# Three-branch attention block with gated merge, feed-forward layer and final norm

A Trainium2 kernel in raw Bass, and a series of changes to it. Each change is traced through the code, then its result is given.

SP streams weight chunks into four `raw` slots; ACT rounds each unit to `w_hi` and DVE forms the remainder `w_lo`, both four units ahead of PE, which multiplies unit by unit into pairs of `acc` banks. The input `x` is first transposed on PE through `acc` and split into `hT_hi` and `hT_lo`, then eleven projection blocks, four gate passes, an output projection and the feed-forward layer follow. Sixteen attention items (fox, diff, swa) run in steps placed by `STEP_AT` between the weight units, each step divided into `part_a` and `part_b` on PE, ACT and DVE. Counting semaphores order everything: `raw_landed`, `hi_ready`, `lo_ready` and `unit_used` for weights, `turned` counts for transposes, and the `at_` semaphores for attention.

## The inputs

The reference program's inputs, by name, type and shape:

~~~text
x: float32 [1, 256, 2048]
w_in: float32 [1, 2048, 5126]
b_forget: float32 [1, 6]
lambda_q1: float32 [1, 64]
lambda_k1: float32 [1, 64]
lambda_q2: float32 [1, 64]
lambda_k2: float32 [1, 64]
diff_subln_g: float32 [1, 128]
swa_sinks: float32 [1, 6]
rel_bias_table: float32 [32, 10]
w_branch_fox: float32 [1, 768, 2048]
w_branch_diff: float32 [1, 512, 2048]
w_branch_swa: float32 [1, 768, 2048]
w_gate: float32 [1, 2048, 6144]
b_gate: float32 [1, 6144]
w_out: float32 [1, 2048, 2048]
norm_mix_g: float32 [1, 2048]
norm_ffn_g: float32 [1, 2048]
w_ffn_gate: float32 [1, 2048, 5632]
w_ffn_up: float32 [1, 2048, 5632]
w_ffn_down: float32 [1, 5632, 2048]
norm_final_g: float32 [2048]
~~~

## The kernel

This version passes the check below. Parts that the changes do not touch are left out, as marked.

~~~python
from contextlib import ExitStack
import numpy as np
import concourse.bass as bass
from concourse import mybir
F32 = mybir.dt.float32
F32R = mybir.dt.float32r
ALU = mybir.AluOpType
ACT = mybir.ActivationFunctionType
AX = mybir.AxisListType
P = 128
SEQ = 256
HALVES = SEQ // P
D = 2048
EPS = 1e-6
NEG = -1e30
HD = 128
FOX, DIFF, SWA, SWA_KV = 6, 4, 6, 2
FOX_Q, FOX_K, FOX_V, FOX_F = 0, FOX * HD, 2 * FOX * HD, 3 * FOX * HD
DIFF_Q = FOX_F + FOX
DIFF_K, DIFF_V = DIFF_Q + DIFF * HD, DIFF_Q + 2 * DIFF * HD
SWA_Q = DIFF_Q + 3 * DIFF * HD
SWA_K = SWA_Q + SWA * HD
SWA_V = SWA_K + SWA_KV * HD
IN_W = SWA_V + SWA_KV * HD
LAM_INIT = 0.8 - 0.6 * 1.0
CHUNK = 64
BUCKETS, MAX_DIST = 32, 128
REL_HEADS = DIFF + SWA
RELS = 3 * P - 1
PWS = [DIFF_Q // 5] * 6 + [470] * 4
PWS += [IN_W - sum(PWS)]
PB = len(PWS)
PCOL = [sum(PWS[:b]) for b in range(PB)]
REST = IN_W - DIFF_Q
CB = 512
NCB = D // CB
BRANCHES = 3
D_FF = 5632
FB = D_FF // CB
GATE_PAIR, BRANCH_PAIR = (0, 1, 0), (1, 0, 1)
PROJ_PAIR, INPUT_PAIR = (1, 0), (1, 0, 2, 3)
KT = D // P
BU = KT // 2
U_GATE = PB * BU
GATE_UNITS = (BRANCHES + 1) * BU
U_OUT = U_GATE + NCB * GATE_UNITS
U_FFN = U_OUT + NCB * BU
FFN_UNITS = 3 * BU
U_FFN1 = U_FFN + 2 * BU
U_TAIL = U_FFN1 + (FB - 1) * FFN_UNITS
UNITS = U_TAIL + BU
RING = 4
RAW = 4
BRANCH_K = (FOX, DIFF, SWA)
BRANCH_UNITS = [(b, k) for b in range(BRANCHES) for k in range(0, BRANCH_K[b], 2)]
TURN_M = NCB
TURN_X = 2 * NCB
TURN_A = 3 * NCB
NITEMS = FOX + DIFF + SWA
NMAPS = FOX + 2 * DIFF + SWA
STEP_AT = [47, 50, 53, 56, 59, 62, 74, 77, 80, 83, 90, 93, 96, 99, 102, 105, 108, 111]
BIAS_AT, FORGET_AT = 40, 40
class At:
    def __init__(self, i, j=None, stride=0):
        self.i, self.j, self.stride = i, j, stride
    def plus(self, k):
        return At(self.i + k, self.j, self.stride)
    def count(self, per=1, times=1, plus=0):
        base = times * (self.i // per) + plus
        return base if self.j is None else self.j * (times * self.stride // per) + base
class Lin:
    def __init__(self, base, j=None, step=0):
        self.base, self.j, self.step = base, j, step
    def plus(self, k):
        v = self.base + k
        return v if self.j is None else self.j * self.step + v
# ... lines 77 to 89 left out
def build(nc, x_d, w_in, b_forget, lq1, lk1, lq2, lk2, subln_g, sinks, rel_table, w_fox, w_diff, w_swa,
          w_gate, b_gate, w_out, mix_g, ffn_g, w_fg, w_fu, w_fd, final_g, consts, onehot, out_d):
    scratch = nc.dram_tensor("rel_rows", (REL_HEADS, RELS), F32, kind="Internal").ap()
    items = attention_items()
    with ExitStack() as ctx:
        def sb(name, shape, dt=F32, where=ctx):
            return where.enter_context(nc.sbuf_tensor(name, shape, dt))
        def sem(name):
            return ctx.enter_context(nc.semaphore(name))
# ... lines 99 to 114 left out
        with ExitStack() as late:
# ... lines 116 to 120 left out
            merged = sb("merged", [P, HALVES, CB], where=late)
        with ExitStack() as last:
            silu = sb("silu", [P, HALVES, CB], where=last)
            hidden = sb("hidden", [P, HALVES, CB], where=last)
            sq_junk = sb("sq_junk", [P, 2, CB], where=last)
            fin_g = sb("fin_g", [P, D], where=last)
        x = xbuf[:, :].rearrange("p (h d) -> p h d", h=HALVES)
        def two_maps(k):
            return 0 <= k < NITEMS and len(items[k][6]) == 2
        def proj(h, c, n=P):
            if isinstance(c, int) and c >= DIFF_Q:
                return proj_rest[:, h, c - DIFF_Q:c - DIFF_Q + n]
            return proj_fox[:, h, bass.ds(c, n)]
        anti = cst[:, 0:128]
        neg_tri = cst[:, 128:640].rearrange("p (t q) -> p t q", t=2)
# ... lines 136 to 162 left out
        acc = [[ctx.enter_context(nc.psum_tensor(f"acc{p}{h}", [P, CB], F32)) for h in range(HALVES)]
               for p in range(4)]
        x_landed = [sem(f"x_landed{n}") for n in range(NCB)]
        x_again = sem("x_again")
        ident_landed = sem("ident_landed")
        small_landed = sem("small_landed")
        prep_landed = sem("prep_landed")
        gains_turned, gains_ready = sem("gains_turned"), sem("gains_ready")
        rows_ready, rows_stored, flipped_landed = sem("rows_ready"), sem("rows_stored"), sem("flipped_landed")
        head_landed = sem("head_landed")
        raw_landed = [sem(f"raw_landed{i}") for i in range(RAW)]
        bias_landed = [sem(f"bias_landed{b}") for b in range(BRANCHES)]
        hi_ready, lo_ready, unit_used = sem("hi_ready"), sem("lo_ready"), sem("unit_used")
        turned, turned_hi, turned_lo = sem("turned"), sem("turned_hi"), sem("turned_lo")
        proj_act, proj_dve = sem("proj_act"), sem("proj_dve")
        squared, var_ready, root_ready, rstd_ready = (sem(n) for n in ("squared", "var_ready", "root_ready", "rstd_ready"))
        vec_made, bt_turned, bt_ready = sem("vec_made"), sem("bt_turned"), sem("bt_ready")
        z_saved, gate_ready, branch_read, merge_step, m_ready = (
            sem(n) for n in ("z_saved", "gate_ready", "branch_read", "merge_step", "m_ready"))
        x_added, silu_ready, hidden_ready = (
            sem(n) for n in ("x_added", "silu_ready", "hidden_ready"))
# ... lines 184 to 192 left out
        block = ctx.enter_context(nc.Block())
        def k_tiles(w):
            return w[0, :, :].rearrange("(t p) n -> p t n", p=P)
        @block.sync
        def _(sp):
            xv = x_d[0, :, :].rearrange("(h p) d -> p h d", p=P)
            def chunk(u, w, k, cols_, width=CB, part=None):
                slot = (u.i // 2) % RAW
                if u.i // 2 >= RAW and not (part and part[0]):
                    sp.wait_ge(lo_ready, u.count(plus=2 - 2 * RAW))
                first, tiles = part or (0, 4)
                sp.dma_start(raw[:, slot, first:first + tiles, 0:width], k_tiles(w)[:, k:k + tiles, cols_])\
                    .then_inc(raw_landed[slot], 32 * tiles // 4)
            def load_proj(u, col, width):
                for c in range(4):
                    chunk(u.plus(2 * c), w_in, 4 * c, bass.ds(col, width), width)
            sp.dma_start(ident[:, :], consts[:, 0:P]).then_inc(ident_landed, 16)
            for n in range(NCB):
                sp.dma_start(x[:, :, n * CB:(n + 1) * CB], xv[:, :, n * CB:(n + 1) * CB]).then_inc(x_landed[n], 16)
                if n == 0:
                    for k, landed, by in ((0, head_landed, 16), (2, raw_landed[0], 32)):
                        sp.dma_start(raw[:, 0, k:k + 2, 0:PWS[0]], k_tiles(w_in)[:, k:k + 2, 0:PWS[0]])\
                            .then_inc(landed, by)
                if n == 3:
                    chunk(At(2), w_in, 4, bass.ds(0, PWS[0]), PWS[0])
            for c in (2, 3):
                chunk(At(2 * c), w_in, 4 * c, bass.ds(0, PWS[0]), PWS[0])
            with sp.Fori(0, 5) as j:
                load_proj(At(BU, j, BU), j * PWS[0] + PWS[0], PWS[0])
            with sp.Fori(0, 4) as j:
                load_proj(At(6 * BU, j, BU), j * PWS[6] + PCOL[6], PWS[6])
            load_proj(At(10 * BU), PCOL[10], PWS[10])
            def load_gates(u, n, first):
                for b in range(BRANCHES):
                    for c in range(4):
                        chunk(u.plus(BU * b + 2 * c), w_gate, 4 * c, bass.ds(n * CB + b * D, CB))
                    if not first:
                        sp.wait_ge(z_saved, Lin(2 * (b + 1) - 2 * BRANCHES, n, 2 * BRANCHES).plus(0))
                    elif b == 0:
                        sp.wait_ge(at_lo, FOX)
                    bg = b_gate[0:1, bass.ds(n * CB + b * D, CB)].broadcast_to([P, CB])
                    sp.dma_start(gbias[:, b, :], bg).then_inc(bias_landed[b], 16)
                tiles = [(w, k) for w, kt in zip((w_fox, w_diff, w_swa), BRANCH_K) for k in range(0, kt, 2)]
                for c in range(4):
# ... lines 237 to 243 left out
            load_gates(At(U_GATE), 0, True)
            sp.wait_ge(at_lo, NITEMS)
            for n in range(NCB):
                sp.dma_start(x[:, :, n * CB:(n + 1) * CB], xv[:, :, n * CB:(n + 1) * CB]).then_inc(x_again, 16)
            with sp.Fori(1, NCB) as n:
                load_gates(At(U_GATE, n, GATE_UNITS), n, False)
# ... lines 250 to 255 left out
            def load_down(u, f):
                for c in range(NCB):
                    slot = (u.i // 2 + c) % RAW
                    sp.wait_ge(lo_ready, u.count(plus=2 * c + 2 - 2 * RAW))
                    src = w_fd[0, bass.ds(f * CB, CB), :].rearrange("(t p) n -> p t n", p=P)
                    sp.dma_start(raw[:, slot, :, :], src[:, :, c * CB:(c + 1) * CB]).then_inc(raw_landed[slot], 32)
            load_ffn(At(U_FFN), w_fg, 0)
            load_ffn(At(U_FFN + BU), w_fu, 0)
# ... lines 264 to 271 left out
            for n in range(NCB):
                sp.wait_ge(out_ready, HALVES * (n + 1))
                sp.dma_start(ov[:, :, n * CB:(n + 1) * CB], x[:, :, n * CB:(n + 1) * CB]).then_inc(out_stored, 16)
            sp.wait_ge(out_stored, 16 * NCB)
        @block.gpsimd
        def _(pool):
# ... lines 278 to 280 left out
            pool.dma_start(tab, rel_table).then_inc(prep_landed, 16)
            pool.dma_start(cst[:, :], consts[:, P:P + 1408]).then_inc(small_landed, 16)
            pool.dma_start(bforget, b_forget.broadcast_to([P, FOX])).then_inc(small_landed, 16)
            pool.dma_start(sink_c, sinks.broadcast_to([P, SWA])).then_inc(small_landed, 16)
# ... lines 285 to 291 left out
            pool.dma_start(flipped.rearrange("p (h k) -> p h k", h=REL_HEADS),
                           bass.AP(scratch.tensor, 0, [[1, P], [RELS, REL_HEADS], [1, SEQ]])).then_inc(flipped_landed, 16)
        SMALL = 16 * 8
        @block.tensor
        def _(pe):
            def unit(u, pair, xh, xl, kts, first, last_, width=CB, at_kt=None):
                s = u.i % RING
                pe.wait_ge(hi_ready, u.count(plus=1))
# ... lines 300 to 309 left out
                mm.then_inc(unit_used, 1)
            def turn(src, pair):
                for kt in range(4):
                    for h in range(HALVES):
                        at = (kt % 2) * SEQ + h * P
                        mm = nc.tensor.transpose(acc[pair][kt // 2][:, at:at + P], src[:, h, kt * P:(kt + 1) * P],
                                                 ident[:, :])
                    if kt % 2:
                        mm.then_inc(turned, 1)
            pe.wait_ge(ident_landed, 48)
            nc.tensor.transpose(acc[3][1][:, 0:2 * KT], gain_rows, ident[0:2 * KT, 0:2 * KT]).then_inc(gains_turned, 1)
            for n in range(NCB):
                pe.wait_ge(x_landed[n], 16)
                if n == 3:
                    pe.wait_ge(gains_ready, 1)
                turn(x[:, :, n * CB:(n + 1) * CB], INPUT_PAIR[n])
            def proj_block(u, pair, width, at_unit=None, first=False):
                if not first:
                    pe.wait_ge(hi_ready, u.count(plus=1 - RING))
                    pe.wait_ge(lo_ready, u.count(plus=1 - RING))
                for i in range(BU):
                    if first:
                        pe.wait_ge(turned_lo, max(i + 1, 2))
                    unit(u.plus(i), pair, hT_hi, hT_lo, (2 * i, 2 * i + 1), i == 0, i == BU - 1, width)
                    if at_unit:
                        at_unit(u.i + i)
# ... lines 336 to 348 left out
            def scores(k, i):
                kind, head, _, _, _, _, maps = items[k]
                m, t, o = maps[i], qkT[k % 2], acc[2][1]
                pe.wait_ge(at_Tev, k + 1)
                if m:
                    pe.wait_ge(at_max, m)
                else:
                    pe.wait_ge(negc_ready, 1)
                r = slice(64 * i, 64 * i + 64) if kind == "diff" else slice(0, P)
                fox = kind == "fox"
                nc.tensor.matmul(o[:, 0:P], t[r, 0:P], t[r, SEQ:SEQ + P], start=True, stop=not fox)
                if fox:
                    l0 = lf[:, 0, head:head + 1].broadcast_to([P, P])
                    l1 = lf[:, 1, head:head + 1].broadcast_to([P, P])
                    nc.tensor.matmul(o[:, 0:P], l0, neg_tri[:, 0, 0:P], start=False, stop=True)
                mm = nc.tensor.matmul(o[:, P:3 * P], t[r, P:2 * P], t[r, SEQ:2 * SEQ], start=True, stop=not fox)
                if fox:
                    nc.tensor.matmul(o[:, P:3 * P], l0, neg_tri[:, 0, :], start=False, stop=False)
                    mm = nc.tensor.matmul(o[:, 2 * P:3 * P], l1, neg_tri[:, 1, P:2 * P], start=False, stop=True)
                mm.then_inc(at_S, 1)
            def part_a(s):
                if 0 <= s - 3 < NITEMS and items[s - 3][0] == "diff":
                    k = s - 3
                    pe.wait_ge(y_ready, k - FOX + 1)
                    pe.wait_ge(at_PTev, k + 2)
                    for h in range(HALVES):
                        mm = nc.tensor.transpose(acc[3][0][:, h * P:(h + 1) * P], ytok[k % 2][:, h * P:(h + 1) * P],
                                                 ident[:, :])
                    mm.then_inc(y_turned, 1)
                if s < NITEMS:
                    _, _, qc, kc, _, _, _ = items[s]
                    if s:
                        pe.wait_ge(at_Tev, s)
                    saved = {"fox": 5, "diff": 9, "swa": PB}[items[s][0]]
                    pe.wait_ge(proj_act, saved)
                    pe.wait_ge(proj_dve, saved)
                    for i, c in enumerate((qc, kc)):
                        for h in range(HALVES):
                            at = i * SEQ + h * P
                            mm = nc.tensor.transpose(acc[2][0][:, at:at + P], proj(h, c), ident[:, :])
                    mm.then_inc(at_T, 1)
                if two_maps(s - 1):
                    scores(s - 1, 1)
                if 0 <= s - 2 < NITEMS:
                    k = s - 2
                    kind, _, _, _, vc, _, _ = items[k]
                    pe.wait_ge(at_PTev, k + 1)
                    if k and items[k - 1][0] == "diff":
                        pe.wait_ge(y_ready, k - FOX)
                    elif k:
                        pe.wait_ge(at_lo, k)
                    o, t = acc[3][1], pT[k % 2]
                    v0, v1 = proj(0, vc), proj(1, vc)
                    if kind == "diff":
                        nc.tensor.matmul(o[:, 0:P], t[:, 0:P], v0, start=True, stop=True)
                        nc.tensor.matmul(o[:, P:2 * P], t[:, P:2 * P], v0, start=True, stop=False)
                        mm = nc.tensor.matmul(o[:, P:2 * P], t[:, 2 * P:3 * P], v1, start=False, stop=True)
                    else:
                        nc.tensor.matmul(o[:, 0:2 * P], v0, t[:, 0:2 * P], start=True, stop=False)
                        mm = nc.tensor.matmul(o[:, P:2 * P], v1, t[:, 2 * P:3 * P], start=False, stop=True)
                    mm.then_inc(at_PV, 1)
            def part_b(s):
                if s < NITEMS:
                    scores(s, 0)
                if not two_maps(s - 1):
                    turn_probabilities(s - 1)
            def turn_probabilities(k):
                if 0 <= k < NITEMS:
                    pe.wait_ge(at_norm, k + 1)
                    if k:
                        pe.wait_ge(at_PTev, k)
                    if k >= 2 and items[k - 2][0] == "diff":
                        pe.wait_ge(at_lo, k - 1)
                    p = sc[k % 2][0]
                    for i in range(3):
                        mm = nc.tensor.transpose(acc[3][0][:, i * P:(i + 1) * P], p[:, i * P:(i + 1) * P], ident[:, :])
                    mm.then_inc(at_PT, 1)
            def attention(u):
                if u == BIAS_AT:
                    pe.wait_ge(flipped_landed, 16)
                    pe.wait_ge(small_landed, SMALL)
                    flip_bias(range(4))
                if u == BIAS_AT + 3:
                    pe.wait_ge(bt_ready, 4)
                    flip_bias((4,))
                if u == FORGET_AT + 5:
                    forget_sums()
                if u in STEP_AT:
                    part_a(STEP_AT.index(u))
                if u - 1 in STEP_AT:
                    part_b(STEP_AT.index(u - 1))
                if u - 2 in STEP_AT and two_maps(STEP_AT.index(u - 2) - 1):
                    turn_probabilities(STEP_AT.index(u - 2) - 1)
            proj_block(At(0), PROJ_PAIR[0], PWS[0], first=True)
            pe.wait_ge(prep_landed, 32)
            nc.tensor.matmul(acc[2][0][0:REL_HEADS, 0:RELS], tab, oh, start=True, stop=True).then_inc(vec_made, 1)
            with pe.Fori(0, 2) as j:
                proj_block(At(BU, j, 2 * BU), PROJ_PAIR[1], PWS[0])
                proj_block(At(2 * BU, j, 2 * BU), PROJ_PAIR[0], PWS[0])
            for b in range(5, PB):
                proj_block(At(b * BU), PROJ_PAIR[b % 2], PWS[b], attention)
            def gates(u, n, first):
                nth = Lin(0, n, 2 * BRANCHES) if not first else Lin(0)
                for b in range(BRANCHES):
# ... lines 453 to 455 left out
                    elif b < 2:
                        pe.wait_ge(branch_read, nth.plus(2 * (b + 2) - 2 * BRANCHES))
                    else:
                        pe.wait_ge(z_saved, nth.plus(2))
                    for i in range(BU):
                        unit(u.plus(b * BU + i), GATE_PAIR[b], hT_hi, hT_lo, (2 * i, 2 * i + 1), i == 0, i == BU - 1)
                        if b == 0 and i == 1 and not first:
                            pe.wait_ge(m_ready, Lin(0, n, 2).plus(0))
                            pe.wait_ge(turned_lo, Lin(2 * TURN_M - 2, n, 2).plus(0))
                            turn(merged, 3)
                        if first:
                            attention(u.i + b * BU + i)
                for i, (b, k) in enumerate(BRANCH_UNITS):
                    if k == 0:
                        if b == 2:
                            pe.wait_ge(branch_read, nth.plus(2))
                        else:
                            pe.wait_ge(z_saved, nth.plus(2 * (b + 2)))
                        base = sum(BRANCH_K[:b])
                        if first:
                            pe.wait_ge(at_lo, (FOX, FOX + DIFF, NITEMS)[b])
                    unit(u.plus(BRANCHES * BU + i), BRANCH_PAIR[b], yT_hi, yT_lo, (base + k, base + k + 1), k == 0,
                         k + 2 == BRANCH_K[b])
            gates(At(U_GATE), 0, True)
            with pe.Fori(1, NCB) as n:
                gates(At(U_GATE, n, GATE_UNITS), n, False)
            for n in range(NCB):
                if n < 2:
                    pe.wait_ge(branch_read, 2 * BRANCHES * (NCB - 1) + (4, 6)[n])
                else:
                    pe.wait_ge(x_added, HALVES * (n - 1))
                for i in range(BU):
                    if n == 0 and i in (0, 6):
                        pe.wait_ge(turned_lo, 2 * TURN_X - (2 if i == 0 else 0))
                    unit(At(U_OUT + n * BU + i), n % 2, mT_hi, mT_lo, (2 * i, 2 * i + 1), i == 0, i == BU - 1)
# ... lines 491 to 497 left out
            def down(u, added):
                for c, pair in enumerate((2, 1, 2, 3)):
                    if c == 2:
                        pe.wait_ge(x_added, added.plus(2))
                    for i in range(2):
                        unit(u.plus(2 * c + i), pair, yT_hi, yT_lo, (2 * i, 2 * i + 1), i == 0, i == 1)
# ... lines 504 to 524 left out
            with pe.Fori(0, FB - 1) as j:
# ... lines 526 to 535 left out
                up_or_gate(u.plus(2 * BU), 1)
            added = Lin(HALVES * NCB * FB)
            turn_hidden(2 * FB, added)
            pe.wait_ge(turned_lo, 2 * TURN_A + 2 * FB)
            down(At(U_TAIL), added)
        @block.scalar
        def _(act):
            def split(u, width=CB, halves=False):
                s, r = u.i % RING, (u.i // 2) % RAW
                if halves and u.i == 0:
                    act.wait_ge(head_landed, 16)
                elif halves or u.i % 2 == 0:
                    act.wait_ge(raw_landed[r], u.count(2 * RAW, 32, 32))
                if u.i >= RING:
                    act.wait_ge(unit_used, u.count(plus=1 - RING))
                half = 2 * (u.i % 2)
                nc.scalar.activation(w_hi[:, s, :, 0:width], raw[:, r, half:half + 2, 0:width], ACT.Copy)\
                    .then_inc(hi_ready, 1)
            def turn_hi(seen, pair, dst, gain=None):
                for b in range(2):
                    act.wait_ge(turned, seen.plus(b + 1))
                    if gain is None:
                        op = nc.scalar.activation(dst(2 * b, 2), acc[pair][b][:, :].rearrange("p (k t) -> p k t", k=2),
                                                  ACT.Copy)
                    else:
                        for k in range(2):
                            op = nc.scalar.activation(dst(2 * b + k, 1)[:, 0, :], acc[pair][b][:, k * SEQ:(k + 1) * SEQ],
                                                      ACT.Copy, scale=gain(2 * b + k))
                    op.then_inc(turned_hi, 1)
            def hT_at(n):
                return lambda kt, m: hT_hi[:, 4 * n + kt:4 * n + kt + m, :]
            def gain(row, n):
                return lambda kt: gcol[:, row, 4 * n + kt:4 * n + kt + 1]
            def square(k, n):
                for h in range(HALVES):
                    if k or h:
                        act.wait_ge(squared, HALVES * k + h)
                    nc.scalar.activation(squares_to[h], x[:, h, n * CB:(n + 1) * CB], ACT.Square,
                                         accum_out=ss[:, h * NCB + n:h * NCB + n + 1]).then_inc(squared, 1)
            def root(k):
                act.wait_ge(var_ready, k + 1)
                nc.scalar.activation(lnv, var, ACT.Ln).then_inc(act_step, 1)
                steps[0] += 1
                act.wait_ge(act_step, steps[0])
                nc.scalar.activation(rst, lnv, ACT.Exp, scale=-0.5).then_inc(root_ready, 1)
            for i, g in enumerate((mix_g, ffn_g)):
                act.dma_start(gain_rows[i * KT:(i + 1) * KT, :], g[0, :].rearrange("(t p) -> t p", p=P))\
                    .then_inc(ident_landed, 16)
            act.preload_act_table_set("natural_log_exp_and_others")
            steps = [0]
            squares_to = [proj(h, IN_W - CB, CB) for h in range(HALVES)]
            act.wait_ge(gains_ready, 1)
            for n in range(NCB):
                turn_hi(Lin(2 * n), INPUT_PAIR[n], hT_at(n), gain(0, n))
                if n < 2:
                    split(At(2 * n), PWS[0], halves=n == 0)
                    split(At(2 * n + 1), PWS[0], halves=n == 0)
            def first_block(i):
                if i < NCB:
                    square(i, i)
                if i == 6:
                    act.wait_ge(lam_dots, 2)
                    nc.scalar.activation(lame, lam2, ACT.Exp).then_inc(lam_exps, 1)
                    root(0)
            def proj_ticks(u, col, width, then=None, after=None):
                for i in range(BU):
                    split(u.plus(i + RING), (width, then or width)[i // 4])
                    if after:
                        after(u.i + i)
                act.wait_ge(unit_used, u.count(plus=BU))
                act.wait_ge(rstd_ready, 1)
                nc.scalar.activation(proj(0, col, width), acc[PROJ_PAIR[(u.i // BU) % 2]][0][:, 0:width], ACT.Copy,
                                     scale=rst[:, 0:1]).then_inc(proj_act, 1)
            def forget_logs():
                act.wait_ge(zf_ready, 1)
                nc.scalar.activation(absz, zf, ACT.Abs).then_inc(act_step, 1)
                act.wait_ge(act_step, steps[0] + 1)
                nc.scalar.activation(ez, absz, ACT.Exp, scale=-1.0).then_inc(act_step, 1)
                act.wait_ge(act_step, steps[0] + 2)
                nc.scalar.activation(absz, ez, ACT.Ln, bias=1.0).then_inc(ez_ready, 1)
                steps[0] += 2
            def exps(k, i):
                kind, head, _, _, _, _, maps = items[k]
                m, t = maps[i], sc[k % 2][i]
                act.wait_ge(at_max, m + 1)
                for h, (a, b) in enumerate(((0, P), (P, 3 * P))):
                    op = nc.scalar.activation(t[:, a:b], t[:, a:b], ACT.Exp, bias=nmax[:, 2 * m + h:2 * m + h + 1],
                                              accum_out=sums[:, 2 * m + h:2 * m + h + 1])
                if kind == "swa":
                    op = nc.scalar.activation(sink_e[:, 2 * head:2 * head + 2], nmax[:, 2 * m:2 * m + 2], ACT.Exp,
                                              bias=sink_c[:, head:head + 1])
                op.then_inc(at_exp, 1)
            def part_a(s):
                if 0 <= s - 3 < NITEMS and items[s - 3][0] == "diff":
                    act.wait_ge(y_turned, s - 3 - FOX + 1)
                    nc.scalar.activation(yT_hi[:, items[s - 3][5], :], acc[3][0][:, 0:SEQ], ACT.Copy,
                                         scale=sub_g).then_inc(at_hi, 1)
                if s < NITEMS:
                    kind = items[s][0]
                    act.wait_ge(at_T, s + 1)
                    if s == 0:
                        act.wait_ge(bt_ready, 5)
                    if s >= 2:
                        act.wait_ge(at_S, items[s - 2][6][-1] + 1)
                    scale = float((HD // 2 if kind == "diff" else HD) ** -0.5)
                    nc.scalar.activation(qkT[s % 2][:, 0:SEQ], acc[2][0][:, 0:SEQ], ACT.Copy, scale=scale)
                    nc.scalar.activation(qkT[s % 2][:, SEQ:], acc[2][0][:, SEQ:], ACT.Copy).then_inc(at_Tev, 1)
                if two_maps(s - 1):
                    exps(s - 1, 1)
                if 0 <= s - 2 < NITEMS:
                    k = s - 2
                    act.wait_ge(at_PV, k + 1)
                    o = acc[3][1]
                    if items[k][0] == "diff":
                        for h in range(HALVES):
                            if k > FOX or h:
                                act.wait_ge(y_squared, 2 * (k - FOX) + h)
                            nc.scalar.activation(junk_a, o[:, h * P:(h + 1) * P], ACT.Square, accum_out=ysq[:, h:h + 1])\
                                .then_inc(y_squared, 1)
                    else:
                        nc.scalar.activation(yT_hi[:, items[k][5], :], o[:, 0:SEQ], ACT.Copy).then_inc(at_hi, 1)
            def part_b(s):
                if 0 <= s - 2 < NITEMS and items[s - 2][0] == "diff":
                    act.wait_ge(y_var, s - 2 - FOX + 1)
                    nc.scalar.activation(yln, yvar, ACT.Ln).then_inc(act_step, 1)
                    steps[0] += 1
                    act.wait_ge(act_step, steps[0])
                    nc.scalar.activation(yr, yln, ACT.Exp, scale=-0.5).then_inc(y_root, 1)
                if not two_maps(s - 1):
                    save_probabilities(s - 1)
                if s < NITEMS:
                    exps(s, 0)
            def save_probabilities(k):
                if 0 <= k < NITEMS:
                    act.wait_ge(at_PT, k + 1)
                    if k >= 2:
                        act.wait_ge(at_PV, k - 1)
                    nc.scalar.activation(pT[k % 2], acc[3][0][:, 0:3 * P], ACT.Copy).then_inc(at_PTev, 1)
            def attention(u):
                if u == FORGET_AT + 1:
                    forget_logs()
                if u in STEP_AT:
                    part_a(STEP_AT.index(u))
                if u - 1 in STEP_AT:
                    part_b(STEP_AT.index(u - 1))
                if u - 2 in STEP_AT and two_maps(STEP_AT.index(u - 2) - 1):
                    save_probabilities(STEP_AT.index(u - 2) - 1)
            proj_ticks(At(0), 0, PWS[0], after=first_block)
            with act.Fori(0, 2) as j:
                proj_ticks(At(BU, j, 2 * BU), j * (2 * PWS[0]) + PWS[0], PWS[0])
                proj_ticks(At(2 * BU, j, 2 * BU), j * (2 * PWS[0]) + 2 * PWS[0], PWS[0])
            for b in range(5, PB):
                proj_ticks(At(b * BU), PCOL[b], PWS[b], (PWS + [CB])[b + 1], attention)
            def gate_ticks(u, n, first):
                nth = Lin(0) if first else Lin(0, n, 2 * BRANCHES)
                for i in range(GATE_UNITS):
                    split(u.plus(i + RING))
                    if first:
                        attention(u.i + i)
                    if i == 2 and not first:
                        turn_hi(Lin(2 * TURN_M - 2, n, 2), 3, lambda kt, m: mT_hi[:, bass.ds(4 * n - 4 + kt, m), :])
                    if i % BU == BU - 1 and i < BRANCHES * BU:
                        b = i // BU
                        for g in (range(BRANCHES) if b == BRANCHES - 1 else ()) if first else (b,):
                            act.wait_ge(z_saved, nth.plus(2 * (g + 1)))
                            nc.scalar.activation(gate[:, g, :, :], gate[:, g, :, :], ACT.Sigmoid).then_inc(gate_ready, 1)
            gate_ticks(At(U_GATE), 0, True)
            with act.Fori(1, NCB) as n:
                gate_ticks(At(U_GATE, n, GATE_UNITS), n, False)
            squares_to = [sq_junk[:, h, :] for h in range(HALVES)]
            for n in range(NCB):
                for i in range(BU):
                    split(At(U_OUT + n * BU + i + RING))
                    if i == 2 and n == 0:
                        turn_hi(Lin(2 * TURN_X - 2), 3, lambda kt, m: mT_hi[:, 4 * NCB - 4 + kt:4 * NCB - 4 + kt + m, :])
# ... lines 711 to 746 left out
        def _(dve):
            steps = [0]
            def link(op):
                steps[0] += 1
                op.then_inc(dve_step, 1)
                dve.wait_ge(dve_step, steps[0])
            def split(u, width=CB):
                s, r = u.i % RING, (u.i // 2) % RAW
                half = 2 * (u.i % 2)
                dve.wait_ge(hi_ready, u.count(plus=1))
                nc.vector.tensor_tensor(w_lo[:, s, :, 0:width], raw[:, r, half:half + 2, 0:width],
                                        w_hi[:, s, :, 0:width].bitcast(F32), ALU.subtract).then_inc(lo_ready, 1)
            def turn_lo(seen, pair, dst, hi, gain=None):
                for b in range(2):
                    dve.wait_ge(turned_hi, seen.plus(b + 1))
# ... lines 762 to 771 left out
            def at_of(t, n):
                return lambda kt, m: t[:, 4 * n + kt:4 * n + kt + m, :]
            def gain(row, n):
                return lambda kt: gcol[:, row, 4 * n + kt:4 * n + kt + 1]
            def newton(r, v, t):
# ... lines 777 to 796 left out
            def first_block(i):
                if i == 5:
                    dve.wait_ge(small_landed, SMALL)
                    link(nc.vector.tensor_tensor(lamv[:, 0, :], lamv[:, 0, :], lamv[:, 1, :], ALU.mult))
                    link(nc.vector.tensor_tensor(lamv[:, 2, :], lamv[:, 2, :], lamv[:, 3, :], ALU.mult))
                    nc.vector.reduce_sum(lam2[:, 0:1], lamv[:, 0, :], AX.X).then_inc(lam_dots, 1)
                    nc.vector.reduce_sum(lam2[:, 1:2], lamv[:, 2, :], AX.X).then_inc(lam_dots, 1)
                    variance(0)
                if i == 7:
                    dve.wait_ge(lam_exps, 1)
                    link(nc.vector.tensor_tensor(neglam, lame[:, 1:2], lame[:, 0:1], ALU.subtract))
                    link(nc.vector.tensor_scalar(neglam, neglam, -LAM_INIT, None, ALU.add))
                    link(nc.vector.tensor_scalar(sub_g, sub_g, 1.0 - LAM_INIT, None, ALU.mult))
                    rstd(0)
            def proj_ticks(u, col, width, then=None, after=None):
                for i in range(BU):
                    split(u.plus(i + RING), (width, then or width)[i // 4])
                    if after:
                        after(u.i + i)
                dve.wait_ge(unit_used, u.count(plus=BU))
                dve.wait_ge(rstd_ready, 1)
                nc.vector.tensor_scalar(proj(1, col, width), acc[PROJ_PAIR[(u.i // BU) % 2]][1][:, 0:width],
                                        rst[:, 1:2], None, ALU.mult).then_inc(proj_dve, 1)
# ... lines 820 to 835 left out
            def forget_logs():
                dve.wait_ge(ez_ready, 1)
                link(nc.vector.tensor_scalar(zf, zf, 0.0, None, ALU.min))
                nc.vector.tensor_tensor(logf, zf, absz, ALU.subtract).then_inc(logf_ready, 1)
# ... lines 840 to 894 left out
            def part_a(s):
                if 0 <= s - 3 < NITEMS and items[s - 3][0] == "diff":
                    k = s - 3
                    dve.wait_ge(at_hi, k + 1)
                    nc.vector.scalar_tensor_tensor(out=yT_lo[:, items[k][5], :], in0=acc[3][0][:, 0:SEQ], scalar=sub_g,
                                                   in1=yT_hi[:, items[k][5], :].bitcast(F32), op0=ALU.mult,
                                                   op1=ALU.subtract).then_inc(at_lo, 1)
                if two_maps(s - 1):
                    maxima(s - 1, 1)
                if 0 <= s - 1 < NITEMS:
                    normed(s - 1)
                if 0 <= s - 2 < NITEMS:
                    k = s - 2
                    if items[k][0] == "diff":
                        dve.wait_ge(y_squared, 2 * (k - FOX) + 2)
                        nc.vector.tensor_scalar(yvar, ysq, 1.0 / HD, EPS, ALU.mult, ALU.add).then_inc(y_var, 1)
                    else:
                        dve.wait_ge(at_hi, k + 1)
                        nc.vector.tensor_tensor(yT_lo[:, items[k][5], :], acc[3][1][:, 0:SEQ],
                                                yT_hi[:, items[k][5], :].bitcast(F32), ALU.subtract).then_inc(at_lo, 1)
            def part_b(s):
                if s < NITEMS:
                    maxima(s, 0)
                if 0 <= s - 2 < NITEMS and items[s - 2][0] == "diff":
                    k = s - 2
                    dve.wait_ge(y_root, k - FOX + 1)
                    link(newton(yr, yvar, yt))
                    for h in range(HALVES):
                        op = nc.vector.tensor_scalar(ytok[k % 2][:, h * P:(h + 1) * P], acc[3][1][:, h * P:(h + 1) * P],
                                                     yr[:, h:h + 1], None, ALU.mult)
                    op.then_inc(y_ready, 1)
# ... lines 926 to 948 left out
            def gate_ticks(u, n, first):
                nth = Lin(0) if first else Lin(0, n, 2 * BRANCHES)
                step4 = Lin(0) if first else Lin(0, n, 4)
                nth3 = Lin(0) if first else Lin(0, n, BRANCHES)
                for i in range(GATE_UNITS):
                    split(u.plus(i + RING))
                    if first:
                        attention(u.i + i)
                    if i == 2 and not first:
                        turn_lo(Lin(2 * TURN_M - 2, n, 2), 3, lambda kt, m: mT_lo[:, bass.ds(4 * n - 4 + kt, m), :],
                                lambda kt, m: mT_hi[:, bass.ds(4 * n - 4 + kt, m), :])
                    if i % BU == BU - 1 and i < BRANCHES * BU:
                        b = i // BU
                        dve.wait_ge(unit_used, u.count(plus=i + 1))
                        dve.wait_ge(bias_landed[b], 16 if first else n * 16 + 16)
                        for h in range(HALVES):
                            nc.vector.scalar_tensor_tensor(out=gate[:, b, h, :], in0=acc[GATE_PAIR[b]][h][:, :], scalar=rst[:, h:h + 1],
                                                           in1=gbias[:, b, :], op0=ALU.mult, op1=ALU.add)\
                                .then_inc(z_saved, 1)
                    at = i - BRANCHES * BU
                    if at >= 0 and BRANCH_UNITS[at][1] + 2 == BRANCH_K[BRANCH_UNITS[at][0]]:
                        b = BRANCH_UNITS[at][0]
                        dve.wait_ge(unit_used, u.count(plus=i + 1))
                        dve.wait_ge(gate_ready, nth3.plus(b + 1))
                        for h in range(HALVES):
                            dst = merged[:, h, :] if b == 0 else gate[:, b, h, :]
                            nc.vector.tensor_tensor(dst, acc[BRANCH_PAIR[b]][h][:, :], gate[:, b, h, :], ALU.mult)\
                                .then_inc(branch_read, 1)
                        if b:
                            for h in range(HALVES):
                                dve.wait_ge(branch_read, nth.plus(2 * b + h + 1))
                                if b == 2:
                                    dve.wait_ge(merge_step, Lin(0, step4.j, 2).plus(h + 1))
                                nc.vector.tensor_tensor(merged[:, h, :], merged[:, h, :], gate[:, b, h, :], ALU.add)\
                                    .then_inc(merge_step if b == 1 else m_ready, 1)
                dve.wait_ge(m_ready, Lin(2, step4.j, 2).plus(0))
            gate_ticks(At(U_GATE), 0, True)
            with dve.Fori(1, NCB) as n:
# ... lines 987 to 1047 left out
_INS = ["x", "w_in", "b_forget", "lambda_q1", "lambda_k1", "lambda_q2", "lambda_k2", "diff_subln_g", "swa_sinks",
# ... lines 1049 to 1069 left out
def kernel(**inputs):
# ... lines 1071 to 1078 left out
    for name, a in data:
        arrays[f"in_{name}_dram"] = a
        args.append(nc.dram_tensor(f"in_{name}_dram", a.shape, _mybir.dt.from_np(a.dtype), kind="ExternalInput").ap())
    args.append(nc.dram_tensor("out_0_dram", (1, SEQ, D), F32, kind="ExternalOutput").ap())
# ... lines 1083 to 1086 left out
~~~

## The check

Each version is built for the chip and then run in the instruction-level simulator with its race detector on. The run must end, and the outputs must be finite and agree with the reference within bounds. A version can fail by a data race (a PSUM bank conflict among them), a semaphore race, a deadlock, NaN or inf, wrong values, a read of memory that it has not written, or a refusal by the build. The simulator fills memory that was never written with NaN and refuses most reads of bytes that still belong to an earlier tile.

## Change 1, to the kernel above

~~~diff
--- before.py
+++ after.py
@@ -696,9 +696,8 @@
                         turn_hi(Lin(2 * TURN_M - 2, n, 2), 3, lambda kt, m: mT_hi[:, bass.ds(4 * n - 4 + kt, m), :])
                     if i % BU == BU - 1 and i < BRANCHES * BU:
                         b = i // BU
-                        for g in (range(BRANCHES) if b == BRANCHES - 1 else ()) if first else (b,):
-                            act.wait_ge(z_saved, nth.plus(2 * (g + 1)))
-                            nc.scalar.activation(gate[:, g, :, :], gate[:, g, :, :], ACT.Sigmoid).then_inc(gate_ready, 1)
+                        act.wait_ge(z_saved, nth.plus(2 * (b + 1)))
+                        nc.scalar.activation(gate[:, b, :, :], gate[:, b, :, :], ACT.Sigmoid).then_inc(gate_ready, 1)
             gate_ticks(At(U_GATE), 0, True)
             with act.Fori(1, NCB) as n:
                 gate_ticks(At(U_GATE, n, GATE_UNITS), n, False)
@@ -899,7 +898,7 @@
                     nc.vector.scalar_tensor_tensor(out=yT_lo[:, items[k][5], :], in0=acc[3][0][:, 0:SEQ], scalar=sub_g,
                                                    in1=yT_hi[:, items[k][5], :].bitcast(F32), op0=ALU.mult,
                                                    op1=ALU.subtract).then_inc(at_lo, 1)
-                if two_maps(s - 1):
+                if 0 <= s - 1 < NITEMS and len(items[s - 1][6]) == 2:
                     maxima(s - 1, 1)
                 if 0 <= s - 1 < NITEMS:
                     normed(s - 1)
~~~

The scalar engine's first gate pass now applies each branch's Sigmoid at that branch's last unit instead of all three at the last branch's last unit, and the vector `part_a` spells out its two-map test. Two things are to be checked: whether each earlier `z_saved` wait can be met without a cycle through the interleaved `attention` steps, and whether the new guard admits exactly the items `two_maps` admitted.

In the first pass `u.i` is 88 and `nth` is `Lin(0)`, so ACT waits for `z_saved` 2, 4 and 6 at `i` = 7, 15 and 23. At `i` = 7 it has already run the split of unit 99, itself behind `unit_used >= 96`, and `attention(95)`. DVE's two increments follow its split of unit 99 (`hi_ready >= 100`), its `attention(95)`, `unit_used >= 96` and `bias_landed[0] >= 16`. PE runs unit 95 before `attention(95)`. SP's first bias load follows chunks needing at most `lo_ready` 94 + 2 - 8 = 88, and `at_lo >= 6`, which DVE reaches in `part_a(7)` at unit 77.

All that these need from ACT therefore stands ahead of the new wait in ACT's queue, and `i` = 15 and 23 give the same picture with `unit_used` 104 and 112. No circle forms. `gate_ready` still rises 1, 2, 3 in branch order, which is what DVE's `nth3.plus(b + 1)` counts.

`two_maps(k)` returns `0 <= k < NITEMS and len(items[k][6]) == 2`. With `k` = `s - 1` that is the new guard, so `maxima(s - 1, 1)` runs on the same steps as ACT's `exps(s - 1, 1)`.

Verdict: it passes the check.

Result: the version passed the check.

## Change 2, on top of change 1

~~~diff
--- before.py
+++ after.py
@@ -58,7 +58,7 @@
 TURN_A = 3 * NCB
 NITEMS = FOX + DIFF + SWA
 NMAPS = FOX + 2 * DIFF + SWA
-STEP_AT = [47, 50, 53, 56, 59, 62, 74, 77, 80, 83, 90, 93, 96, 99, 102, 105, 108, 111]
+STEP_AT = [47, 50, 53, 56, 59, 62, 74, 77, 80, 83, 90, 92, 95, 97, 99, 102, 104, 107]
 BIAS_AT, FORGET_AT = 40, 40
 class At:
     def __init__(self, i, j=None, stride=0):
@@ -206,15 +206,10 @@
             def load_proj(u, col, width):
                 for c in range(4):
                     chunk(u.plus(2 * c), w_in, 4 * c, bass.ds(col, width), width)
-            sp.dma_start(ident[:, :], consts[:, 0:P]).then_inc(ident_landed, 16)
             for n in range(NCB):
                 sp.dma_start(x[:, :, n * CB:(n + 1) * CB], xv[:, :, n * CB:(n + 1) * CB]).then_inc(x_landed[n], 16)
-                if n == 0:
-                    for k, landed, by in ((0, head_landed, 16), (2, raw_landed[0], 32)):
-                        sp.dma_start(raw[:, 0, k:k + 2, 0:PWS[0]], k_tiles(w_in)[:, k:k + 2, 0:PWS[0]])\
-                            .then_inc(landed, by)
-                if n == 3:
-                    chunk(At(2), w_in, 4, bass.ds(0, PWS[0]), PWS[0])
+                if n in (0, 3):
+                    chunk(At(n // 3 * 2), w_in, n // 3 * 4, bass.ds(0, PWS[0]), PWS[0])
             for c in (2, 3):
                 chunk(At(2 * c), w_in, 4 * c, bass.ds(0, PWS[0]), PWS[0])
             with sp.Fori(0, 5) as j:
@@ -387,7 +382,7 @@
                             at = i * SEQ + h * P
                             mm = nc.tensor.transpose(acc[2][0][:, at:at + P], proj(h, c), ident[:, :])
                     mm.then_inc(at_T, 1)
-                if two_maps(s - 1):
+                if 0 <= s - 1 < NITEMS and len(items[s - 1][6]) == 2:
                     scores(s - 1, 1)
                 if 0 <= s - 2 < NITEMS:
                     k = s - 2
@@ -410,10 +405,8 @@
             def part_b(s):
                 if s < NITEMS:
                     scores(s, 0)
-                if not two_maps(s - 1):
-                    turn_probabilities(s - 1)
-            def turn_probabilities(k):
-                if 0 <= k < NITEMS:
+                if 0 <= s - 1 < NITEMS:
+                    k = s - 1
                     pe.wait_ge(at_norm, k + 1)
                     if k:
                         pe.wait_ge(at_PTev, k)
@@ -437,8 +430,6 @@
                     part_a(STEP_AT.index(u))
                 if u - 1 in STEP_AT:
                     part_b(STEP_AT.index(u - 1))
-                if u - 2 in STEP_AT and two_maps(STEP_AT.index(u - 2) - 1):
-                    turn_probabilities(STEP_AT.index(u - 2) - 1)
             proj_block(At(0), PROJ_PAIR[0], PWS[0], first=True)
             pe.wait_ge(prep_landed, 32)
             nc.tensor.matmul(acc[2][0][0:REL_HEADS, 0:RELS], tab, oh, start=True, stop=True).then_inc(vec_made, 1)
@@ -481,7 +472,7 @@
                 gates(At(U_GATE, n, GATE_UNITS), n, False)
             for n in range(NCB):
                 if n < 2:
-                    pe.wait_ge(branch_read, 2 * BRANCHES * (NCB - 1) + (4, 6)[n])
+                    pe.wait_ge(branch_read, 2 * BRANCHES * NCB)
                 else:
                     pe.wait_ge(x_added, HALVES * (n - 1))
                 for i in range(BU):
@@ -540,11 +531,9 @@
             down(At(U_TAIL), added)
         @block.scalar
         def _(act):
-            def split(u, width=CB, halves=False):
+            def split(u, width=CB):
                 s, r = u.i % RING, (u.i // 2) % RAW
-                if halves and u.i == 0:
-                    act.wait_ge(head_landed, 16)
-                elif halves or u.i % 2 == 0:
+                if u.i % 2 == 0:
                     act.wait_ge(raw_landed[r], u.count(2 * RAW, 32, 32))
                 if u.i >= RING:
                     act.wait_ge(unit_used, u.count(plus=1 - RING))
@@ -578,6 +567,7 @@
                 steps[0] += 1
                 act.wait_ge(act_step, steps[0])
                 nc.scalar.activation(rst, lnv, ACT.Exp, scale=-0.5).then_inc(root_ready, 1)
+            act.dma_start(ident[:, :], consts[:, 0:P]).then_inc(ident_landed, 16)
             for i, g in enumerate((mix_g, ffn_g)):
                 act.dma_start(gain_rows[i * KT:(i + 1) * KT, :], g[0, :].rearrange("(t p) -> t p", p=P))\
                     .then_inc(ident_landed, 16)
@@ -588,8 +578,8 @@
             for n in range(NCB):
                 turn_hi(Lin(2 * n), INPUT_PAIR[n], hT_at(n), gain(0, n))
                 if n < 2:
-                    split(At(2 * n), PWS[0], halves=n == 0)
-                    split(At(2 * n + 1), PWS[0], halves=n == 0)
+                    split(At(2 * n), PWS[0])
+                    split(At(2 * n + 1), PWS[0])
             def first_block(i):
                 if i < NCB:
                     square(i, i)
@@ -640,7 +630,7 @@
                     scale = float((HD // 2 if kind == "diff" else HD) ** -0.5)
                     nc.scalar.activation(qkT[s % 2][:, 0:SEQ], acc[2][0][:, 0:SEQ], ACT.Copy, scale=scale)
                     nc.scalar.activation(qkT[s % 2][:, SEQ:], acc[2][0][:, SEQ:], ACT.Copy).then_inc(at_Tev, 1)
-                if two_maps(s - 1):
+                if 0 <= s - 1 < NITEMS and len(items[s - 1][6]) == 2:
                     exps(s - 1, 1)
                 if 0 <= s - 2 < NITEMS:
                     k = s - 2
@@ -661,16 +651,14 @@
                     steps[0] += 1
                     act.wait_ge(act_step, steps[0])
                     nc.scalar.activation(yr, yln, ACT.Exp, scale=-0.5).then_inc(y_root, 1)
-                if not two_maps(s - 1):
-                    save_probabilities(s - 1)
-                if s < NITEMS:
-                    exps(s, 0)
-            def save_probabilities(k):
-                if 0 <= k < NITEMS:
+                if 0 <= s - 1 < NITEMS:
+                    k = s - 1
                     act.wait_ge(at_PT, k + 1)
                     if k >= 2:
                         act.wait_ge(at_PV, k - 1)
                     nc.scalar.activation(pT[k % 2], acc[3][0][:, 0:3 * P], ACT.Copy).then_inc(at_PTev, 1)
+                if s < NITEMS:
+                    exps(s, 0)
             def attention(u):
                 if u == FORGET_AT + 1:
                     forget_logs()
@@ -678,8 +666,6 @@
                     part_a(STEP_AT.index(u))
                 if u - 1 in STEP_AT:
                     part_b(STEP_AT.index(u - 1))
-                if u - 2 in STEP_AT and two_maps(STEP_AT.index(u - 2) - 1):
-                    save_probabilities(STEP_AT.index(u - 2) - 1)
             proj_ticks(At(0), 0, PWS[0], after=first_block)
             with act.Fori(0, 2) as j:
                 proj_ticks(At(BU, j, 2 * BU), j * (2 * PWS[0]) + PWS[0], PWS[0])
~~~

Later attention steps move closer, two-map probability turns join `part_b`, the first weight chunk becomes one load, `ident` loads from the scalar queue, and one `branch_read` wait rises. Two things are to be checked: whether the `at_norm`, `at_PT` and `at_PTev` waits in `part_b` stay acyclic under the new `STEP_AT`, and whether `raw_landed[0]` alone covers the splits of units 0 and 1.

The closest entries of the new `STEP_AT` are 2 apart (90 and 92, 95 and 97, 97 and 99, 102 and 104), and `part_b(s)` runs one unit after `part_a(s)`, so it still precedes `part_a(s + 1)`. For a two-map item `k` = `s - 1`, `scores(k, 1)`, `maxima(k, 1)`, `exps(k, 1)` and `normed(k)` all stand in `part_a(s)`. PE's `at_norm` wait in `part_b(s)` looks back to that part, and its `at_PTev >= s - 1` to ACT's `part_b(s - 1)`. ACT's `at_PT >= s` needs PE's `part_b(s)`, whose `scores(s, 0)` needs `at_Tev >= s + 1` from ACT's `part_a(s)`. Nothing PE needs there lies behind ACT's wait, so no circle closes.

`chunk(At(0), ...)` loads tiles 0 to 3 of `raw` slot 0 in one DMA that adds 32. Unit 0 waits for 32 * 0 + 32 = 32. Unit 1 has no wait, but follows on ACT's strict FIFO queue and reads tiles 2 and 3 of that same load.

ACT's three start-up loads give `ident_landed` exactly 48. The raised `branch_read` count, 24, needs `unit_used` 216, the units PE issued before `U_OUT`.

Verdict: it passes the check.

Result: the version passed the check.

## Change 3, on top of change 2

~~~diff
--- before.py
+++ after.py
@@ -125,8 +125,6 @@
             sq_junk = sb("sq_junk", [P, 2, CB], where=last)
             fin_g = sb("fin_g", [P, D], where=last)
         x = xbuf[:, :].rearrange("p (h d) -> p h d", h=HALVES)
-        def two_maps(k):
-            return 0 <= k < NITEMS and len(items[k][6]) == 2
         def proj(h, c, n=P):
             if isinstance(c, int) and c >= DIFF_Q:
                 return proj_rest[:, h, c - DIFF_Q:c - DIFF_Q + n]
@@ -169,7 +167,6 @@
         prep_landed = sem("prep_landed")
         gains_turned, gains_ready = sem("gains_turned"), sem("gains_ready")
         rows_ready, rows_stored, flipped_landed = sem("rows_ready"), sem("rows_stored"), sem("flipped_landed")
-        head_landed = sem("head_landed")
         raw_landed = [sem(f"raw_landed{i}") for i in range(RAW)]
         bias_landed = [sem(f"bias_landed{b}") for b in range(BRANCHES)]
         hi_ready, lo_ready, unit_used = sem("hi_ready"), sem("lo_ready"), sem("unit_used")
@@ -317,7 +314,7 @@
                 pe.wait_ge(x_landed[n], 16)
                 if n == 3:
                     pe.wait_ge(gains_ready, 1)
-                turn(x[:, :, n * CB:(n + 1) * CB], INPUT_PAIR[n])
+                turn(x[:, :, n * CB:(n + 1) * CB], n)
             def proj_block(u, pair, width, at_unit=None, first=False):
                 if not first:
                     pe.wait_ge(hi_ready, u.count(plus=1 - RING))
~~~

The definitions of `two_maps` and `head_landed` are deleted, and the tensor engine's input `turn` takes pair `n` instead of `INPUT_PAIR[n]`. Two things are to be checked: whether the first `proj_block`'s `turned_lo` waits protect transposes in `acc[1]` until both readers finish, and whether `turn_hi` and `turn_lo` read, for each `n`, the `acc` pair that `turn` wrote.

Unit 0 of the first `proj_block` writes pair `PROJ_PAIR[0]`, which is 1, after `turned_lo >= 2`. Input step `n` uses counts 2n + 1 and 2n + 2, so 2 closes step 0 only. With `turn(..., n)`, `acc[1]` now holds the transposes of step 1, counts 3 and 4, which that wait does not cover. The mismatch is real, yet another is met sooner: `turn_lo` waits on `turned_hi`, so count 2 comes only after ACT's reads for step 0.

For `n` = 0, PE puts four transposes into `acc[0][0]` and raises `turned` to 1. ACT's `turn_hi(Lin(2 * n), INPUT_PAIR[n], ...)` has pair 1, waits for `turned >= 1`, and reads `acc[1][0][:, 0:SEQ]`. PE fills that bank in step 1, behind `pe.wait_ge(x_landed[1], 16)`, and raises `turned` to 3 for it.

ACT asks for 1 where 3 would stand for the bank it reads, and PE's earlier gain transpose went to `acc[3][1]`. The first activation of step 0 can therefore run ahead of step 1 and read PSUM in `acc[1][0]` that holds no written data.

Verdict: it reads memory that it has not written, or goes out of bounds.

Result: the version read memory that it had not written, or went out of bounds.

~~~text
RuntimeError: Attempt to read data for psum tensor acc10 (id: 3) accessed memory that's uninitialized
~~~
